# A change to a kernel

A Trainium2 kernel in Tile. Each change is traced through the code before it is run; then its result is given, and at the end why.

## The reference

~~~python
import jax, jax.numpy as jnp
from jax import lax
import numpy as np
D_MODEL = 1024
BATCH = 1
SEQ = 1024
DEPTH = 1
DEC_BATCH = 1
DEC_SEQ = 32
PAST_LEN = 512
CHUNK = 64
C_CONV = D_MODEL // 2
CONV_WIDTH = 31
N_HEADS = 8
HEAD_DIM = 64
D_ATTN = N_HEADS * HEAD_DIM
D_FF = 4 * D_MODEL
Q_BLOCK = 128
LN_EPS = 1e-5
ATTN_SCALE = HEAD_DIM ** -0.5
NEG_INF = -1e30
DN_ALPHA = (2 * DEPTH) ** 0.25
DN_BETA = (8 * DEPTH) ** -0.25
OFF_GLU = 0
OFF_Q = OFF_GLU + 2 * C_CONV
OFF_K = OFF_Q + D_ATTN
OFF_V = OFF_K + D_ATTN
OFF_F = OFF_V + D_ATTN
OFF_G = OFF_F + N_HEADS
D_IN = OFF_G + 2 * D_MODEL
kernel_name = "conformer_conv_fox_gated_hybrid_step"
def _layer_norm(x, g, b):
    xf = x.astype(jnp.float32)
    mu = jnp.mean(xf, axis=-1, keepdims=True)
    var = jnp.mean(jnp.square(xf - mu), axis=-1, keepdims=True)
    y = (xf - mu) * lax.rsqrt(var + LN_EPS) * g.astype(jnp.float32) + b.astype(jnp.float32)
    return y.astype(x.dtype)
def _in_proj(x, w_in, b_f):
    bsz, t, _ = x.shape
    p = jnp.einsum('btd,de->bte', x, w_in)
    u = p[..., OFF_GLU:OFF_GLU + C_CONV] * jax.nn.sigmoid(p[..., OFF_GLU + C_CONV:OFF_Q])
    q = p[..., OFF_Q:OFF_K].reshape(bsz, t, N_HEADS, HEAD_DIM)
    k = p[..., OFF_K:OFF_V].reshape(bsz, t, N_HEADS, HEAD_DIM)
    v = p[..., OFF_V:OFF_F].reshape(bsz, t, N_HEADS, HEAD_DIM)
    logf = jax.nn.log_sigmoid(p[..., OFF_F:OFF_G].astype(jnp.float32) + b_f.astype(jnp.float32))
    g_conv = jax.nn.sigmoid(p[..., OFF_G:OFF_G + D_MODEL])
    g_attn = jax.nn.sigmoid(p[..., OFF_G + D_MODEL:D_IN])
    return u, q, k, v, logf, g_conv, g_attn
def _conv_branch(u_ext, w_dw, b_dw, ln_g, ln_b, w_out):
    y = lax.conv_general_dilated(
        u_ext, w_dw[:, None, :].astype(u_ext.dtype), window_strides=(1,), padding='VALID',
        dimension_numbers=('NWC', 'WIO', 'NWC'), feature_group_count=C_CONV)
    y = jax.nn.silu(_layer_norm(y + b_dw, ln_g, ln_b))
    return jnp.einsum('btc,cd->btd', y, w_out)
def _fox_attend(q, k, v, cq, ck, q_pos, k_pos):
    s = jnp.einsum('bqhd,bkhd->bhqk', q, k).astype(jnp.float32) * ATTN_SCALE
    bias = jnp.swapaxes(cq, 1, 2)[:, :, :, None] - jnp.swapaxes(ck, 1, 2)[:, :, None, :]
    mask = k_pos[None, :] <= q_pos[:, None]
    s = jnp.where(mask, s + bias, NEG_INF)
    p = jax.nn.softmax(s, axis=-1)
    return jnp.einsum('bhqk,bkhd->bqhd', p.astype(v.dtype), v)
def _fox_prompt(q, k, v, logf):
    bsz, t = q.shape[:2]
    c = jnp.cumsum(logf, axis=1)
    k_pos = jnp.arange(t)
    def block(i):
        start = i * Q_BLOCK
        qb = lax.dynamic_slice_in_dim(q, start, Q_BLOCK, axis=1)
        cb = lax.dynamic_slice_in_dim(c, start, Q_BLOCK, axis=1)
        return _fox_attend(qb, k, v, cb, c, start + jnp.arange(Q_BLOCK), k_pos)
    o = lax.map(block, jnp.arange(t // Q_BLOCK))
    return jnp.moveaxis(o, 0, 1).reshape(bsz, t, D_ATTN)
def _fox_sample(q, k, v, logf, cache_k, cache_v, cache_logf):
    bsz, t = q.shape[:2]
    past = cache_k.shape[1]
    k_all = jnp.concatenate([cache_k, k], axis=1)
    v_all = jnp.concatenate([cache_v, v], axis=1)
    c = jnp.cumsum(jnp.concatenate([cache_logf.astype(jnp.float32), logf], axis=1), axis=1)
    o = _fox_attend(q, k_all, v_all, c[:, past:], c, past + jnp.arange(t), jnp.arange(past + t))
    return o.reshape(bsz, t, D_ATTN)
def _tail(x, y_conv, o_attn, g_conv, g_attn, w_attn_out, w_o, ln1_g, ln1_b, w_up, w_down, ln2_g, ln2_b):
    y_attn = jnp.einsum('bte,ed->btd', o_attn, w_attn_out)
    mix = jnp.einsum('btd,de->bte', g_conv * y_conv + g_attn * y_attn, w_o)
    x1 = _layer_norm(DN_ALPHA * x + mix, ln1_g, ln1_b)
    h = jnp.square(jax.nn.relu(jnp.einsum('btd,df->btf', x1, w_up)))
    return _layer_norm(DN_ALPHA * x1 + jnp.einsum('btf,fd->btd', h, w_down), ln2_g, ln2_b)
def setup_inputs(seed: int = 0) -> dict:
    key = jax.random.key(seed)
    ks = jax.random.split(key, 24)
    f32 = jnp.float32
    def nrm(k, shape, scale):
        return jax.random.normal(k, shape, f32) * scale
    return {
        "x_prompt": nrm(ks[0], (BATCH, SEQ, D_MODEL), 1.0),
        "x_sample": nrm(ks[1], (DEC_BATCH, DEC_SEQ, D_MODEL), 1.0),
        "cache_conv": nrm(ks[2], (DEPTH, DEC_BATCH, CONV_WIDTH - 1, C_CONV), 0.5),
        "cache_k": nrm(ks[3], (DEPTH, DEC_BATCH, PAST_LEN, N_HEADS, HEAD_DIM), 1.0),
        "cache_v": nrm(ks[4], (DEPTH, DEC_BATCH, PAST_LEN, N_HEADS, HEAD_DIM), 1.0),
        "cache_logf": jax.nn.log_sigmoid(3.0 + nrm(ks[5], (DEPTH, DEC_BATCH, PAST_LEN, N_HEADS), 1.0)),
        "w_in": nrm(ks[6], (DEPTH, D_MODEL, D_IN), D_MODEL ** -0.5),
        "b_f": 3.0 + nrm(ks[7], (DEPTH, N_HEADS), 0.5),
        "w_dw": nrm(ks[8], (DEPTH, CONV_WIDTH, C_CONV), CONV_WIDTH ** -0.5),
        "b_dw": nrm(ks[9], (DEPTH, C_CONV), 0.02),
        "ln_conv_g": 1.0 + nrm(ks[10], (DEPTH, C_CONV), 0.02),
        "ln_conv_b": nrm(ks[11], (DEPTH, C_CONV), 0.02),
        "w_conv_out": nrm(ks[12], (DEPTH, C_CONV, D_MODEL), C_CONV ** -0.5),
        "w_attn_out": nrm(ks[13], (DEPTH, D_ATTN, D_MODEL), D_ATTN ** -0.5),
        "w_o": nrm(ks[14], (DEPTH, D_MODEL, D_MODEL), DN_BETA * D_MODEL ** -0.5),
        "ln1_g": 1.0 + nrm(ks[15], (DEPTH, D_MODEL), 0.02),
        "ln1_b": nrm(ks[16], (DEPTH, D_MODEL), 0.02),
        "w_up": nrm(ks[17], (DEPTH, D_MODEL, D_FF), D_MODEL ** -0.5),
        "w_down": nrm(ks[18], (DEPTH, D_FF, D_MODEL), DN_BETA * D_FF ** -0.5),
        "ln2_g": 1.0 + nrm(ks[19], (DEPTH, D_MODEL), 0.02),
        "ln2_b": nrm(ks[20], (DEPTH, D_MODEL), 0.02),
    }
def reference(x_prompt, x_sample, cache_conv, cache_k, cache_v, cache_logf,
              w_in, b_f, w_dw, b_dw, ln_conv_g, ln_conv_b, w_conv_out, w_attn_out, w_o,
              ln1_g, ln1_b, w_up, w_down, ln2_g, ln2_b):
    xp, xs = x_prompt, x_sample
    conv_p, k_p, v_p, lf_p = [], [], [], []
    conv_s, k_s, v_s, lf_s = [], [], [], []
    hist = CONV_WIDTH - 1
    for l in range(DEPTH):
        u, q, k, v, logf, gc, ga = _in_proj(xp, w_in[l], b_f[l])
        u_ext = jnp.pad(u, ((0, 0), (hist, 0), (0, 0)))
        y_conv = _conv_branch(u_ext, w_dw[l], b_dw[l], ln_conv_g[l], ln_conv_b[l], w_conv_out[l])
        o_attn = _fox_prompt(q, k, v, logf)
        xp = _tail(xp, y_conv, o_attn, gc, ga, w_attn_out[l], w_o[l],
                   ln1_g[l], ln1_b[l], w_up[l], w_down[l], ln2_g[l], ln2_b[l])
        conv_p.append(u_ext[:, -hist:])
        k_p.append(k)
        v_p.append(v)
        lf_p.append(logf)
        u, q, k, v, logf, gc, ga = _in_proj(xs, w_in[l], b_f[l])
        u_ext = jnp.concatenate([cache_conv[l].astype(u.dtype), u], axis=1)
        y_conv = _conv_branch(u_ext, w_dw[l], b_dw[l], ln_conv_g[l], ln_conv_b[l], w_conv_out[l])
        o_attn = _fox_sample(q, k, v, logf, cache_k[l], cache_v[l], cache_logf[l])
        xs = _tail(xs, y_conv, o_attn, gc, ga, w_attn_out[l], w_o[l],
                   ln1_g[l], ln1_b[l], w_up[l], w_down[l], ln2_g[l], ln2_b[l])
        conv_s.append(u_ext[:, -hist:])
        k_s.append(k)
        v_s.append(v)
        lf_s.append(logf)
    return (xp, xs,
            jnp.stack(conv_p), jnp.stack(k_p), jnp.stack(v_p), jnp.stack(lf_p),
            jnp.stack(conv_s), jnp.stack(k_s), jnp.stack(v_s), jnp.stack(lf_s))
_drawn_inputs = setup_inputs
def setup_inputs(seed=0):
    import zlib
    import numpy as np
    out = dict(_drawn_inputs(seed))
    spreads = {}
    factors = {'cache_logf': 54.624,
     'b_dw': 8.0,
     'ln_conv_g': 23.718,
     'ln_conv_b': 24.564,
     'ln1_g': 2.745,
     'ln1_b': 2.741,
     'ln2_g': 8.194,
     'ln2_b': 8.374,
     'cache_k': 3.655}
    for name, (base, spread) in spreads.items():
        noise = np.random.default_rng([zlib.crc32(name.encode()), seed]).standard_normal(out[name].shape)
        drawn = base * np.exp(spread * noise) if base else spread * noise
        out[name] = __import__('jax').numpy.asarray(drawn.astype(out[name].dtype))
    for name, factor in factors.items():
        out[name] = (out[name] * factor).astype(out[name].dtype)
    return out
~~~

## The kernel

This version passes the check below. Parts that the changes do not touch are left out, as marked.

~~~python
from itertools import chain
from contextlib import ExitStack, contextmanager
import numpy as np
import concourse.bass as bass
from concourse import mybir
from concourse._compat import with_exitstack
F32 = mybir.dt.float32
F32R = mybir.dt.float32r
BF16 = mybir.dt.bfloat16
AF = mybir.ActivationFunctionType
ALU = mybir.AluOpType
AX = mybir.AxisListType
PSUM = bass.MemoryType.PSUM
P = 128
D = 1024
SEQ = 1024
DEC = 32
T = SEQ + DEC
NCH = 3
CH = T // NCH
PAST = 512
NKS = PAST + DEC
# ... lines 23 to 25 left out
H = 8
DH = 64
D_FF = 4096
# ... lines 29 to 31 left out
KD = D // P
NJ = C_CONV // P
UE = HIST + SEQ + HIST + DEC
NC = SEQ + HIST + DEC
CC = NC // 3
NT = SEQ // P
FB = 4
NFB = D_FF // P // FB
RW = 1040
VW = 260
RB = 4
RAWB = 4
GA = 6
# ... lines 45 to 47 left out
YM = 2
# ... lines 49 to 52 left out
GB = 2
ROWS = range(NT)
MUS = "n2"
SBIAS = 0
VBIAS = 1000
RBIAS = 1000
KM = 3
PSUB = (0, 2)
# ... lines 61 to 72 stand in the diff
PRM = {}
NPRM = 0
for _name, _w in (("w_dw", NJ * WID), ("b_dw", NJ), ("lcg", NJ), ("lcb", NJ), ("l1g", KD),
                  ("l1b", KD), ("l2g", KD), ("l2b", KD), ("bf", H)):
    PRM[_name] = NPRM
    NPRM += _w
class Issue:
    def __init__(self, nc):
        self.nc = nc
        self.t = dict.fromkeys(("pe", "act", "dve", "pool", "dma"), 0.0)
        self.at, self.free, self.last = {}, {}, {}
        self.background = []
        self.filler, self.quota = [], 0.0
# ... lines 86 to 174 left out
    def dma(self, out, in_, queue=None):
        self.run("dma", max(450, Issue.size(out) * out.shape[0] * 4 / 360), [out], [in_])
        out, in_ = (t.bitcast(F32) if t.dtype == F32R else t for t in (out, in_))
        (queue or self.nc.sync).dma_start(out, in_)
# ... lines 179 to 181 left out
        self.nc.tensor.matmul(ps, lhsT=w, rhs=x, start=start, stop=stop)
# ... lines 183 to 185 left out
    def act(self, out, in_, func, bias=None, **kw):
        aps = [] if bias is None else [bias]
        self.run("act", self.size(in_) * 0.81 + (62 if self.psum(in_) else 103) + 93 * len(aps),
                 [out] + [v for k, v in kw.items() if k == "accum_out"], [in_] + aps)
        if bias is not None:
            kw["bias"] = bias
        self.nc.scalar.activation(out, in_, func, **kw)
# ... lines 193 to 195 left out
    def tt(self, out, a, b, op, eng="dve"):
        n = self.size(out)
        self.run(eng, n * 1.01 + 80 if eng == "dve" else n * 1.97 + 150, [out], [a, b])
        (self.nc.vector if eng == "dve" else self.nc.gpsimd).tensor_tensor(out, a, b, op)
# ... lines 200 to 211 left out
    def tile(self, shape, dtype, name, tag=None, bufs=1):
        if tag is None:
            return self.pool.tile(shape, dtype, name=name)
        t = self.pool.tile(shape, dtype, name=name, tag=tag, bufs=bufs)
        used = self.used.setdefault(tag, [])
        used.append(t.tensor.name)
        if len(used) > bufs:
            self.issue.free[used[-1]] = self.issue.last.get(used[-1 - bufs], 0.0) + 60
        return t
def col(t, k):
    return t[:, k * P:(k + 1) * P]
def f32(t):
    return t.bitcast(F32)
@with_exitstack
def hybrid_layer(ctx: ExitStack, tc, io):
    nc = tc.nc
    I = Issue(nc)
    dma, mm, act, cp, tt, ts, stt = I.dma, I.mm, I.act, I.cp, I.tt, I.ts, I.stt
    ADD, SUB, MUL, MAX, MIN = ALU.add, ALU.subtract, ALU.mult, ALU.max, ALU.min
# ... lines 231 to 237 left out
    chunks = [slice(c * CH, (c + 1) * CH) for c in range(NCH)]
    qk_s = {n: tc.dram_tile([H * DH, T], F32, name=f"{n}_s") for n in ("qh", "ql", "kh", "kl")}
    v_s = tc.dram_tile([H, P, NT, P], F32, name="v_s")
    vn_s = tc.dram_tile([H, DEC, P], F32, name="vn_s")
    c_s = tc.dram_tile([4, P, P], F32, name="c_s")
    g_s = tc.dram_tile([16, P, T], F32, name="g_s")
# ... lines 244 to 250 stand in the diff
    eps = const.tile([P, 1], F32, name="eps")
    nc.gpsimd.memset(eps, EPS)
    tiny = const.tile([P, 1], F32, name="tiny")
    act(tiny, eps, AF.Sigmoid)
    def par(name, j):
        return prm[:, PRM[name] + j:PRM[name] + j + 1]
    plan = [io["w_in"][m] for j in range(NJ) for m in (NJ + j, j)]
    plan += [io["w_v"][half, g] for half in range(2) for g in range(2)]
    plan += [io["w_in"][m + j] for j in range(4) for m in (8, 12)]
    plan += [io["w_in"][16 + m] for m in range(16)]
# ... lines 261 to 267 stand in the diff
    held = dict(raw=0, parts=0)
    kept = {NWO + m: lambda m=m: [row(7 + m + n, f"{x}_wo{m}") for n, x in enumerate(("whi", "wlo"))] for m in range(1, KD, 2)}
    class Weights:
        def __init__(self):
            self.raw, self.parts, self.taken, self.done, self.halves = [], [], 0, 0, 0
            self.engine, self.limit = "dve", NWO + 1
        def load(self):
            i = len(self.raw)
            held["raw"] += 1
            self.raw.append(ring.tile([P, RW // 2], F32, tag="raw", bufs=RAWB, name=f"raw{i}"))
            w = plan[i // 2]
            n = w.shape[1] // 2
            dma(self.raw[i][:, :n], w[:, i % 2 * n:(i % 2 + 1) * n])
        def split(self):
            i = self.halves
            self.halves += 1
            if i % 2 == 0:
                if i // 2 in kept:
                    self.parts.append(kept[i // 2]())
                else:
                    held["parts"] += 1
                    self.parts.append([ring.tile([P, RW], F32R, tag=x, bufs=RB, name=f"{x}{i // 2}") for x in ("whi", "wlo")])
            n = plan[i // 2].shape[1] // 2
            hi, lo = (t[:, i % 2 * n:(i % 2 + 1) * n] for t in self.parts[-1])
            raw = self.raw[i][:, :n]
# ... lines 293 to 303 left out
        def take(self):
            self.ahead()
            i = self.taken
            while self.halves < 2 * i + 2:
                if len(self.raw) == self.halves:
                    self.load()
                self.split()
            self.taken += 1
            return self.parts[i]
# ... lines 313 to 316 left out
    class Sums:
        def __init__(self, units):
            self.units, self.n, self.raw, self.sums, self.src, self.parts, self.pool = units, -5, {}, {}, {}, {}, None
        def load(self, u, i):
            if u < len(self.units):
                t = ring.tile([P, RW // 2], F32, tag="raw", bufs=RAWB, name=f"sraw{u}_{i}")[:, :512]
                dma(t, self.units[u][i])
                self.raw[u, i] = t
# ... lines 325 to 328 left out
        def step(self):
# ... lines 330 to 332 left out
            if u < len(self.units):
                raw = [self.raw.get((u, i)) for i in range(4)]
# ... lines 335 to 344 left out
                if (n + 5) % 2 == 0:
                    self.tiles = [ring.tile([P, RW], F32R, tag=x, bufs=RB, name=f"s{x}{n + 5}") for x in ("whi", "wlo")]
# ... lines 347 to 356 left out
    W = Weights()
# ... lines 358 to 360 left out
    I.always = W.ahead
    def mm3(ps, terms, late=False, low=False):
        order = [(0, i, j) for i in range(len(terms)) for j in range(3)]
        if late:
            order.sort(key=lambda o: o[2] == 2)
        if low:
            order.sort(key=lambda o: o[2] == 1)
        n = len(order)
        for s, (_, i, j) in enumerate(order):
            wh, wl, xh, xl = terms[i]
            mm(ps, wl if j == 2 else wh, xl if j == 1 else xh, s == 0, s == n - 1)
            if s % (8 if low else 6) == (7 if low else 5) and s < n - 1:
                yield False
        yield True
    def dense(ps, terms, late=False):
        for _ in mm3(ps, terms, late):
            I.service()
    xp = ctx.enter_context(pool("x"))
    def row(i, name, dtype=F32R):
        return xp.tile([P, T], dtype, tag=f"x{i}", bufs=1, name=name)
    xh = [row(k, f"xh{k}") for k in range(KD)]
# ... lines 382 to 388 stand in the diff
            parts = {}
            for c in range(NCH):
                if c not in parts:
                    two = range(c, NCH) if split and c == NCH - 2 else (c,)
                    for b in two:
                        ps = banks(f"g{m}_{b}")[:, :CH]
                        parts[b] = ps, mm3(ps, on_x(w, b), low=len(two) > 1)
                    if len(two) > 1:
                        for b in two:
                            for _ in range(2):
                                next(parts[b][1])
                                yield None
                        xh_read()
                ps, steps = parts[c]
                for last in steps:
                    if not last:
# ... lines 405 to 411 stand in the diff
    with pool("conv") as pv_, pool("a") as pa, pool("pa", space=PSUM) as psa:
        num = [0]
        def bank(name):
            num[0] += 1
            return psa.tile([P, 512], F32, tag="acc", bufs=8, name=f"ps_{name}_{num[0]}")
        def x_stream():
            raw = []
            def issue():
                i = len(raw)
                if i < 4 * NCH:
                    r = pa.tile([P, 2, CH], F32, tag="xr", bufs=XB, name=f"xr{i}")
                    dma(r, io["x"][2 * (i % 4):2 * (i % 4) + 2, :, chunks[i // 4]].rearrange("k p t -> p k t"))
                    raw.append(r)
            W.load()
            issue()
            W.load()
            for _ in range(XB - 1):
                issue()
                if len(raw) == 4:
                    W.load()
                    W.load()
            W.split()
# ... lines 434 to 449 left out
        ps = bank("warm")[:, :256]
        for _ in range(WARM):
# ... lines 452 to 500 left out
        def conv():
# ... lines 502 to 509 left out
            tiles = [[ca[j][:, cs] for j in range(NJ)] for cs in blocks]
# ... lines 511 to 520 left out
            for c in range(3):
# ... lines 522 to 524 left out
                sq = []
                for i, t in enumerate(tiles[c]):
                    tt(t, t, mu, SUB)
                    sq.append(pv_.tile([P, CC], F32, tag="lnsq", bufs=4, name=f"sq{i}_c{c}"))
# ... lines 529 to 619 left out
        for half in range(2):
            ws = [W.take() for g in range(2)]
            for t in range(9):
                tk = slice(t * P, (t + 1) * P) if t < 8 else slice(T - P, T)
                ps = bank("v")[:, :VW]
                terms = []
# ... lines 626 to 638 left out
                hs = slice(4 * half, 4 * half + 4)
# ... lines 640 to 648 left out
        for m in range(4):
            for name in "qk":
# ... lines 651 to 665 left out
                W.drop()
        for _ in gates(range(GA), bank, pa, "sig", 4):
            I.service()
        I.flush()
    yr = {t: [] for t in ("sh", "sl", "oh", "ol")}
    yw, yc, folded = [], [], []
    def load_o(k):
        for i, t in enumerate(("oh", "ol")):
            yr[t].append(row(8 + 3 * i + k, f"y{t}{k}"))
            dma(yr[t][k], o_s[i][k * P:(k + 1) * P, :])
    def y_terms(b, m, c):
        w = yw[m]
        return [(col(w[0], 4 * b + k), col(w[1], 4 * b + k), h[:, chunks[c]], l[:, chunks[c]])
                for k, (h, l) in enumerate(zip(yr["so"[b] + "h"], yr["so"[b] + "l"]))]
    W.engine = "pool"
    ctx_g = ExitStack()
    pg = ctx_g.enter_context(pool("g", side="right"))
    last_o = [pg.tile([P, T], F32R, name=f"yo{x}3") for x in "hl"]
    g_rows = {}
    def load_gates(m, where, bufs):
        g_rows[m] = [where.tile([P, T], F32, tag=f"gr{i}", bufs=bufs, name=f"yg{i}_{m}") for i in range(2)]
        for i in range(2):
# ... lines 688 to 757 stand in the diff
            def rows(name):
                return qk_s[name][hr, new].rearrange("(n p) t -> p n t", n=2)
            dma(heads(k1)[0:DH, :, PAST:], rows("kh"))
            dma(heads(k1)[DH:P, :, PAST:], rows("kh"))
            dma(heads(k2)[0:DH, :, PAST:], rows("kl"))
            dma(sqv[0][0:DH], rows("qh"))
            dma(sqv[0][DH:P], rows("ql"))
            dma(sqv[1][0:DH], rows("qh"))
            for n in range(2):
                dma(k2[DH:DH + 2, n * NKS:n * NKS + PAST].rearrange("s (t i) -> s t i", i=P), crows[0][2 * g + n, :, 8:12, :])
            dma(heads(k2)[DH:DH + 2, :, PAST:], crows[0][hs, :, 12, 0:DEC].rearrange("h s i -> s h i"))
            dma(sqv[1][DH + 2:DH + 4], crows[1][hs, :, 12, 0:DEC].rearrange("h s i -> s h i"))
            vv = v.rearrange("p (n t) e -> p n t e", n=2)
            dma(vv[0:DEC, :, 4, :], vn_s[hs].rearrange("h p e -> p h e"))
            raw = pb.tile([P, 2, PAST], F32, tag="ckr", bufs=1, name=f"ckr{g}")
            dma(raw, io["cache_k"][hs].rearrange("h p t -> p h t"))
            rv = pb.tile([P, 2, 4, DH], F32, tag="cvr", bufs=1, name=f"cvr{g}")
            dma(rv, io["cache_v"][hs].rearrange("h p t e -> p h t e"))
            def parts():
                kh = heads(k1)[:, :, 0:PAST]
                for n in range(2):
                    yield [raw]
                    cp(kh[:, n, :], raw[:, n, :])
                    tt(heads(k2)[0:DH, n, 0:PAST], raw[0:DH, n, :], f32(kh[0:DH, n, :]), SUB, "pool")
                for n in range(2):
                    yield [rv]
                    cp(vv[:, n, 0:4, 0:DH], rv[:, n])
# ... lines 785 to 796 stand in the diff
            if n < len(units):
                kind, h = units[n]
                loaded[n] = (load_head if kind == "prompt" else load_cached)(h, n)
        def softmax_a(ps, n, tag):
            mn = pb.tile([P, 1], F32, tag="mn", bufs=4, name=f"mn_{tag}")
            I.run("dve", n * 1.01 + 80, [mn], [ps])
            nc.vector.tensor_reduce(mn, ps, axis=AX.X, op=MIN)
            p = pb.tile([P, SEQ], F32, tag="p", bufs=3, name=f"p_{tag}")[:, :n]
            rs = pb.tile([P, 1], F32, tag="rs", bufs=4, name=f"rs_{tag}")
# ... lines 806 to 810 left out
        def fold(pv, n, tag, outs, parts=1, into=None):
            at = 0 if into is None else into[0]
            pr = slice(at, at + DH)
            a, b = (pb.tile([P, 256], F32, tag=x, bufs=1, name=f"{x}_{tag}")[pr, :parts * n] for x in ("oa", "ob"))
            act(a, pv[0:DH, :parts * n], AF.Copy)
            act(b, pv[DH:P, :parts * n], AF.Copy)
# ... lines 817 to 833 left out
        class Rows:
            def __init__(self, ops, h, r, pair):
                self.ops, self.h, self.r, self.pair, self.n = ops, h, r, pair, (r + 1) * P
            def scores(self):
                k1, k2, q1, q2, _ = self.ops
# ... lines 839 to 887 left out
        class Stream:
            def __init__(self, ops, g):
                self.ops, self.g = ops, g
            def scores(self):
                k1, k2, q1, q2, _ = self.ops
# ... lines 893 to 906 left out
            def turn(self):
# ... lines 908 to 911 left out
                for dst, k0, k1 in ((t[:, 0], 0, 4), (t[:, 1, 0:1], 4, 5)):
                    pt = psb.tile([P, 4, P], F32, tag="tr", bufs=2, name=f"ps_str{g}_{k0}")
                    I.fill(p, pt)
                    for kt in range(k0, k1):
                        r = min(P, NKS - kt * P)
                        I.tr(pt[0:r, kt - k0, :], p[:, kt * P:kt * P + r], ident)
                    src = pt[0:r, 0:k1 - k0, 0:2 * DEC]
                    hi, lo = dst[0:r, :, 0:2 * DEC], dst[0:r, :, 2 * DEC:]
                    act(hi, src, AF.Copy)
                    self.rest.append((lo, src, f32(hi)))
            def values(self):
# ... lines 923 to 925 left out
                out = pv[:, 0:4 * DEC].rearrange("p (i n q) -> p n i q", i=2, n=2)
                for n in range(2):
                    for kt in range(5):
                        r = P if kt < 4 else DEC
                        x = self.t[kt].rearrange("p (i n q) -> p n i q", i=2, n=2)[0:r, n]
                        mm(out[:, n], v[0:r, 5 * n + kt, :], x, kt == 0, kt == 4)
# ... lines 932 to 938 stand in the diff
                    load(n + 1)
                    yield Stream(ops, h)
                    continue
                for i, r in enumerate(ROWS):
                    if i % 2 == 0:
                        pair = []
                    if i == 2:
                        load(n + 1)
# ... lines 947 to 949 left out
        I.quota = Q0
        for a0 in chain(work(), (None,) * 3):
            I.quota += ((16 - GA + YM / 2) * 12 - Q0) / (H * NT + H // 2)
# ... lines 953 to 974 left out
    cblocks = [slice(b * CB, (b + 1) * CB) for b in range(NB)]
    num = [0]
    bank_pool, ln_pool = [None], [None]
# ... lines 978 to 989 left out
    def tmp(tag, bufs, name):
        return ln_pool[0].tile([P, LNW], F32, tag=tag, bufs=bufs, name=name)
    def run_sum(cs, m, s, tag, eng="dve"):
# ... lines 993 to 1016 left out
    def norm_out(cs, tag, s, emit, need=()):
        turned.append(False)
        return norm_steps(cs, tag, s, emit, [s, *need], len(turned) - 1)
    def norm_steps(cs, tag, s, emit, need, nth):
        n = cs.stop - cs.start
        tiles = [a[:, cs] for a in acc]
# ... lines 1023 to 1028 left out
        total, sq = None, []
# ... lines 1030 to 1048 left out
    with pool("ps1", space=PSUM) as bank_pool[0]:
        yo = [cbank("yo", "mu", 2)[:, :CB]]
        with pool("y") as py:
# ... lines 1052 to 1070 left out
            for n, (m, b) in enumerate(order):
                if b == 0 and 0 < m < KD - 2:
                    load_gates(m + 2, py, 2)
                while first and len(ahead) < (5 if n < YM * NB else 1):
# ... lines 1075 to 1077 left out
                    ps = cbank("yc")[:, :CB]
                    dense(ps, y_part(0, fm, cblocks[fb]))
                    ahead.append(ps)
                ps = yo.pop() if yo else cbank("yo", "mu", 2)[:, :CB]
                dense(ps, y_part(1, m, cblocks[b]))
                prod = [g[:, cblocks[b]] for g in g_rows[m]]
                for g in prod:
                    act(g, g, AF.Sigmoid)
                tt(prod[0], yc[m][:, cblocks[b]] if m < YM else ahead.pop(0), prod[0], MUL)
                tt(prod[1], ps, prod[1], MUL)
                tt(prod[0], prod[0], prod[1], ADD)
                if merged:
                    split(*merged.pop())
                merged.append((prod[0], m, b))
                if b == NB - 1:
                    W.drop()
            split(*merged.pop())
        ctx_g.close()
        acc = [row(m, f"acc{m}", F32) for m in range(KD)]
        xt = {}
        W.limit, W.engine = NPLAN, "dve"
# ... lines 1099 to 1107 stand in the diff
                if i < len(xorder):
                    m, b = xorder[i]
                    xrs.append(tmp("xr", 3, f"xr2_{i}"))
                    dma(xrs[-1], io["x"][m, :, cblocks[b]])
            tl, th = {}, {}
            step_b = const.tile([P, 4], F32, name="step_b")
            tt(step_b, prm[:, PRM["l1b"] + 4:PRM["l1b"] + 8], prm[:, PRM["l1b"]:PRM["l1b"] + 4], SUB)
            def combine():
                for n, i in enumerate((2, 1, 3, 4)):
                    tl[i] = [row(8 + 2 * n + k, f"tl{i}_{k}") for k in range(2)]
                t1, t2 = slice(0, 2 * CB), slice(2 * CB, T)
                late = []
                def second():
                    while late:
                        i, k, t, hi = late.pop(0)
                        tt(tl[i][k // 2][:, k % 2 * 2 * CB:(k % 2 + 1) * 2 * CB], t, f32(hi), SUB)
                def put(i, k, t, m, cs):
                    if m not in th:
                        th[m] = row(m, f"th{m}")
                    act(th[m][:, cs], t, AF.Copy)
# ... lines 1128 to 1152 left out
            for group in GROUPS:
                sums = {}
                for m in range(KD):
                    again = m in wk
                    w = wk[m] if again else W.take()
                    for b in group:
                        load_x(taken + 2)
                        taken += 1
                        ps = cbank("o")[:, :CB]
                        dense(ps, [(col(w[0], k), col(w[1], k), *mt[b].both(k)) for k in range(KD)])
                        stt(acc[m][:, cblocks[b]], xrs.pop(0), ALPHA, ps, MUL, ADD)
# ... lines 1164 to 1170 stand in the diff
                    xt[b] = xc
                    def emit(m, rstd, tiles, xc=xc, b=b):
                        stt(tiles[m], tiles[m], par("l1g", m), rstd, MUL, MUL)
                        for m in range(max(m - 1, 0), m if m < KD - 1 else KD):
                            t = tiles[m]
                            hi, lo = xc.both(m)
                            act(hi, t, AF.Identity, bias=par("l1b", m))
# ... lines 1178 to 1189 stand in the diff
                        second_half()
            halves = []
            def second_half():
                sp, r, f, b = halves.pop(0)
                tt(sp[:, 1, :], r, f32(sp[:, 0, :]), SUB)
                dma(hp_s[f][:, :, cblocks[b]], sp)
            order = [(f, b) for b in ORDER for f in range(4)] + [(f, b) for f in range(4, 2 * NPL) for b in ORDER]
            sums = combine()
            for n, (f, b) in enumerate(order):
                if len(ws) == f:
                    ws.append(W.take())
                I.finish(x1_norm[b])
                if n >= len(order) - NB:
                    for i in ((0, 1, 2, 3), (), (), ())[n - len(order)]:
                        S.load(0, i)
                    for _ in range((0, 1, 2, 2)[n - len(order)]):
# ... lines 1206 to 1223 stand in the diff
            for _ in sums:
                pass
            while pending:
                rest()
            second_half()
            I.flush()
    def grid(ap):
# ... lines 1231 to 1234 left out
    def product(name, terms):
        ps = pair_bank(name)
        for s, half in enumerate(terms):
            out = ps[:, s, :CB]
            for n, (wh, wl, h, l) in enumerate(half):
                mm(out, wh, h, n == 0, False)
                mm(out, wh, l, False, False)
                mm(out, wl, h, False, n == len(half) - 1)
        return ps[:, :, :CB]
    def x_op(i):
        def get(s, k):
            t1, t2 = cblocks[s], cblocks[2 + s]
            if i in (0, 1, 5):
                return xt[s if i < 2 else 2 + s].both(k if i == 0 else k + 4)
# ... lines 1249 to 1255 stand in the diff
        kind, *at = places[i]
        if kind == "quad":
            return [quad(at[0], x, at[1], f"{name}_").rearrange("p k t -> p (k t)") for x in "hl"]
        if kind == "row":
            return [row(14 + n, f"{name}_{n}") for n in range(2)]
        where = pw if at[0] < 2 else pd
        return [where.tile([P, T], F32R, tag=f"own{at[0]}{n}", bufs=1, name=f"{name}_{n}") for n in range(2)]
    def load_h():
        n = len(loaded)
        if n < 7 * NKB:
            u = unit(f"hu{n}", n % 12)
            for s in range(2):
# ... lines 1268 to 1276 stand in the diff
        def hidden(name):
            return ph.tile([P, 2, CB], F32, tag="r", bufs=8, name=name)
        def parts(r, dst, name, order):
            sp = []
            def first():
                sp.append(ph.tile([P, 2, 2, CB], F32R, tag="sp", bufs=4, name=name))
                act(sp[0].rearrange(order)[:, 0], r, AF.Copy)
            def second():
                hi, lo = (sp[0].rearrange(order)[:, i] for i in range(2))
                tt(lo, r, f32(hi), SUB)
                dma(dst, sp[0] if order.startswith("p s") else sp[0].rearrange("p h s x -> p h (s x)"))
            return first, second
        def operands(name, rs, dst):
            r11, r12, r21, r22 = rs
            t3 = []
            def less(a, b):
                return lambda: tt(a, a, b, SUB)
            def third():
                t3.append(ph.tile([P, 2, CB], F32, tag="t3", bufs=1, name=f"t3_{name}"))
                tt(t3[0], r22, r12, SUB)
# ... lines 1297 to 1320 left out
        for p in PAIRS:
# ... lines 1322 to 1341 left out
            rs, kb, fp = [r11, r12, r21, r22], p // 2 - (NFB - NKB), p % 2
# ... lines 1343 to 1358 left out
            t = pd.tile([P, 2 * CB], F32, tag="x1r", bufs=2, name=f"x1r{m}_{cs.start}")
# ... lines 1360 to 1390 left out
        extra, wd, pw = iter(()), [], None
        pair_bank("skip")
        for kb in range(NKB):
            if kb == 1:
                extra = residual()
            for g in range(2):
                end = kb == NKB - 1 and g == 1
                if end:
                    extra = chain(combined(0), combined(1))
                    x1s = {q: x1_half(2 * q + 1, half2) for q in range(2)}
                for i in range(7):
                    wh, wl = S.step()
                    next(extra, None)
                    if steps:
                        for f in steps.pop(0):
                            f()
                    elif pw is None:
# ... lines 1408 to 1410 left out
                        pd = ctx_d.enter_context(pool("d"))
                    u = loaded[7 * kb + i]
                    for n in range(2):
                        q = 2 * g + n
                        ps = product(f"d{i}", [[(col(wh, 2 * n + f), col(wl, 2 * n + f), u[s][:, 2 * f * CB:(2 * f + 1) * CB],
                                                 u[s][:, (2 * f + 1) * CB:(2 * f + 2) * CB]) for f in range(2)] for s in range(2)])
                        v = total(q, i).rearrange("p (s x) -> p s x", s=2)
                        if kb == 0:
                            act(v, ps, AF.Copy)
                        else:
# ... lines 1421 to 1428 stand in the diff
                        W.limit = NPLAN + (1, 1.5, 1.5, 2, 3, 4, 4)[i]
                        W.ahead()
        for _ in range(4):
            wd.append(W.take())
        for _ in extra:
            pass
        x1s.update({q: x1_half(2 * q + 1, half2) for q in (2, 3)})
        for _ in chain(combined(2), combined(3)):
            pass
# ... lines 1438 to 1440 left out
    ln_pool[0] = ctx.enter_context(pool("l2"))
    LNW, LNQ = max(TAIL), 3
    W.limit = len(plan)
    def output(cs, new=False):
        n = cs.stop - cs.start
        if new:
            out = [row(8 + k, f"out{k}", F32)[:, :2 * n].rearrange("p (k t) -> p k t", k=2) for k in range(4)]
        def emit(m, rstd, tiles):
            t = tiles[m]
# ... lines 1450 to 1469 left out
    def down_first(cs, tiles):
        ps = [cbank("dn")[:, :cs.stop - cs.start] for _ in range(tiles)]
        parts = [mm3(p, down_terms(m, cs)) for m, p in enumerate(ps)]
# ... lines 1473 to 1480 left out
    for i, cs in enumerate(tail):
# ... lines 1482 to 1498 left out
    tiles = [a[:, cs] for a in acc]
    nth, sq, var, s, held_ps = len(turned), [], None, None, {}
# ... lines 1501 to 1532 left out
    ps = cbank("var_last", "var", 1)[:, :n]
# ... lines 1534 to 1539 left out
    early, late = RDVE
# ... lines 1541 to 1553 left out
def _laid_out(inputs):
    a = {n: np.asarray(v) for n, v in inputs.items()}
    c = np.ascontiguousarray
    def tiles(w):
# ... lines 1558 to 1569 left out
    r["w_o"] = tiles(a["w_o"][0])
# ... lines 1571 to 1588 left out
def kernel(**inputs):
# ... lines 1590 to 1593 left out
    arrays, io = {}, {}
    for name, a in _laid_out(inputs).items():
        arrays[f"in_{name}_dram"] = a
        io[name] = nc.dram_tensor(f"in_{name}_dram", a.shape, F32, kind="ExternalInput").ap()
    for name, shape in _OUTS:
        io[name] = nc.dram_tensor(f"out_{name}_dram", shape, F32, kind="ExternalOutput").ap()
# ... lines 1600 to 1615 left out
~~~

## The check

Each version is built for the chip and then run in the instruction-level simulator with its race detector on. The run must end, and the outputs must be finite and agree with the reference within bounds. A version can fail by a data race, a semaphore race, a deadlock, NaN or inf, wrong values, a read of memory that it has not written, or a refusal by the build. The simulator fills memory that was never written with NaN and refuses most reads of bytes that still belong to an earlier tile. Tile gives a tile its slot at its first write; tiles of one tag take their slots in the order in which the code first writes them, while other ready work may be reordered; a deadlock over slots is found when the kernel is built.

## Change 1, to the kernel above

~~~diff
--- before.py
+++ after.py
@@ -61,12 +61,14 @@
 SPOOL = (4, 5)
 RSUB = (3, 4, 5, 6, 7)
 RDVE = ((0, 1), (2,))
-TAIL = (384, 384, 288)
+TAIL = (352, 352, 352)
 CB = T // 4
 NB = 4
 GROUPS = ((0, 2), (1,), (3,))
 ORDER = (0, 2, 1, 3)
 NPL = 3
+NLATE = 4
+WO_AGAIN = (0, 6)
 PAIRS = (*range(4, 15), 3, 15)
 NKB = 6
 NMARGIN = 2000.0
@@ -244,7 +246,7 @@
     s_s = [tc.dram_tile([NJ, P, T], F32, name=f"s{i}_s") for i in range(2)]
     x1_s = tc.dram_tile([KD, P, T], F32, name="x1_s")
     h_s = [[tc.dram_tile([P, 2, 2, 2, CB], F32, name=f"h{b}_{i}_s") for i in range(7)] for b in range(NKB)]
-    hp_s = [tc.dram_tile([P, 2, T], F32, name=f"hp{i}_s") for i in range(4 * (NFB - NKB))]
+    hp_s = [tc.dram_tile([P, T] if i < NLATE else [P, 2, T], F32, name=f"hp{i}_s") for i in range(4 * (NFB - NKB))]
     o_s = [tc.dram_tile([H * DH, T], F32, name=f"o{i}_s") for i in range(2)]
     ident = const.tile([P, P], F32, name="ident")
     prm = const.tile([P, NPRM], F32, name="prm")
@@ -261,7 +263,7 @@
     plan += [io["w_y"][m] for m in range(KD)]
     NWO = len(plan)
     plan += [io["w_o"][m] for m in range(KD)]
-    plan += [io["w_o"][m] for _ in range(2) for m in (0, 6)]
+    plan += [io["w_o"][m] for _ in range(2) for m in WO_AGAIN]
     plan += [io["w_up"][f] for f in range(2 * NPL)]
     NPLAN = len(plan)
     plan += [io["w_down"][fb, og] for og in range(4) for fb in range(NFB - NKB)]
@@ -382,7 +384,7 @@
     xl = [row(KD + k, f"xl{k}") for k in range(KD)]
     def on_x(w, c, rows=None):
         return [(col(w[0], k), col(w[1], k), xh[k][:, chunks[c]], xl[k][:, chunks[c]]) for k in range(KD)]
-    def gates(tiles, banks, staging, tag, bufs, xh_read=None, queue=None):
+    def gates(tiles, banks, staging, tag, bufs, xh_read=None):
         for m in tiles:
             w = W.take()
             split = xh_read is not None and m == tiles[-1]
@@ -405,7 +407,7 @@
                         yield None
                 g = staging.tile([P, CH], F32, tag=tag, bufs=bufs, name=f"gt{m}_{c}")
                 act(g, ps, AF.Copy)
-                dma(g_s[m, :, chunks[c]], g, queue)
+                dma(g_s[m, :, chunks[c]], g)
                 if c == NCH - 1:
                     W.drop()
                 yield None
@@ -688,70 +690,39 @@
             dma(g_rows[m][i], g_s[KD * i + m])
     with pool("b") as pb, pool("pb", space=PSUM) as psb:
         k2s, q2s = [], []
-        for i in range(2):
+        def constants(i):
             k2 = pb.tile([P, 2 * NKS], F32R, name=f"k2_{i}")
-            nc.vector.memset(f32(k2[DH:P, :]), 1.0)
+            nc.gpsimd.memset(f32(k2[DH:P, :]), 1.0)
             q2 = pb.tile([P, SEQ], F32R, name=f"q2_{i}")
             nc.gpsimd.memset(f32(q2[DH:P, :]), 0.0)
-            dma(q2[DH:DH + 2, :], k2[DH:DH + 2, 0:SEQ])
+            nc.gpsimd.memset(f32(q2[DH:DH + 2, :]), 1.0)
             k2s.append(k2)
             q2s.append(q2)
-        sq = [pb.tile([P, 2 * (P + DEC)], F32R, name=f"sq{i}") for i in range(2)]
-        sqv = [t.rearrange("p (n x) -> p n x", n=2)[:, :, 0:DEC] for t in sq]
-        sq1, sq2 = ([t[:, 0:P], t[:, P:2 * P]] for t in sq)
-        for t in sq:
-            nc.gpsimd.memset(f32(t), 0.0)
-        dma(sqv[1][DH:DH + 2], k2s[0][DH:DH + 2, 0:2 * DEC].rearrange("p (n x) -> p n x", n=2))
         crows = [c_s[2 * i:2 * i + 2].rearrange("s (t h) i -> h s t i", h=H) for i in range(2)]
         new = slice(SEQ, T)
         def bbank(name):
             return psb.tile([P, 512], F32, tag="acc", bufs=2, name="ps_" + name)
-        def load_s():
-            for i, t in enumerate(("sh", "sl")):
-                for k in range(4):
-                    yr[t].append(row(4 * i + k, f"y{t}{k}"))
-            for cs in chunks:
-                for k in range(4):
-                    for i, t in enumerate(("sh", "sl")):
-                        dma(yr[t][k][:, cs], s_s[i][k, :, cs])
-        def early():
-            for k in range(min(3, len(folded) // 2)):
-                load_o(k)
-            for m in range(YM):
-                yw.append(W.take())
-                yc.append(row(14 + m, f"yc{m}", F32))
-                for c in range(NCH):
-                    terms = y_terms(0, m, c)
-                    yield [t for t4 in terms for t in t4]
-                    ps = bbank(f"yc{m}_{c}")[:, :CH]
-                    for last in mm3(ps, terms):
-                        if not last:
-                            yield None
-                    act(yc[m][:, chunks[c]], ps, AF.Copy)
-                    yield None
-        I.filler.append([gates(range(GA, 16), bbank, pb, "g", GB, load_s, nc.scalar), None])
-        I.filler.append([early(), None])
         def load_head(h, i):
             hr = slice(h * DH, (h + 1) * DH)
-            k1 = pb.tile([P, 2 * NKS], F32R, tag="k1", bufs=2, name=f"k1_{h}")
-            q1 = pb.tile([P, SEQ], F32R, tag="q1", bufs=2, name=f"q1_{h}")
+            k1 = pb.tile([P, 2 * NKS], F32R, tag=f"k1{i % 2}", bufs=1, name=f"k1_{h}")
+            q1 = pb.tile([P, SEQ], F32R, tag=f"q1{h % 2}", bufs=1, name=f"q1_{h}")
             k2, q2 = k2s[i % 2], q2s[h % 2]
-            v = pb.tile([P, 10, P], F32R, tag="v", bufs=2, name=f"v_{h}")
-            dma(k1[0:DH, 0:SEQ], qk_s["kh"][hr, 0:SEQ])
-            dma(k1[DH:P, 0:SEQ], qk_s["kh"][hr, 0:SEQ])
-            queue = nc.scalar if h == 0 else None
+            v = pb.tile([P, 10, P], F32R, tag=f"v{i % 2}", bufs=1, name=f"v_{h}")
+            queue = nc.gpsimd if h == 0 else None
+            dma(k1[0:DH, 0:SEQ], qk_s["kh"][hr, 0:SEQ], queue)
+            dma(k1[DH:P, 0:SEQ], qk_s["kh"][hr, 0:SEQ], queue)
             dma(q1[0:DH], qk_s["qh"][hr, 0:SEQ], queue)
             dma(q1[DH:P], qk_s["ql"][hr, 0:SEQ], queue)
-            dma(k2[0:DH, 0:SEQ], qk_s["kl"][hr, 0:SEQ])
-            dma(k2[DH:DH + 2, 0:SEQ].rearrange("s (t i) -> s t i", i=P), crows[0][h, :, 0:NT, :])
+            dma(k2[0:DH, 0:SEQ], qk_s["kl"][hr, 0:SEQ], queue)
+            dma(k2[DH:DH + 2, 0:SEQ].rearrange("s (t i) -> s t i", i=P), crows[0][h, :, 0:NT, :], queue)
             dma(q2[0:DH], qk_s["qh"][hr, 0:SEQ], queue)
             dma(q2[DH + 2:DH + 4, :].rearrange("s (t i) -> s t i", i=P), crows[1][h, :, 0:NT, :], queue)
             dma(v[:, 0:NT, :], v_s[h])
             return k1, k2, q1, q2, v
         def load_cached(g, i):
-            k1 = pb.tile([P, 2 * NKS], F32R, tag="k1", bufs=2, name=f"sk1_{g}")
+            k1 = pb.tile([P, 2 * NKS], F32R, tag=f"k1{i % 2}", bufs=1, name=f"sk1_{g}")
             k2 = k2s[i % 2]
-            v = pb.tile([P, 10, P], F32R, tag="v", bufs=2, name=f"sv_{g}")
+            v = pb.tile([P, 10, P], F32R, tag=f"v{i % 2}", bufs=1, name=f"sv_{g}")
             hs, hr = slice(2 * g, 2 * g + 2), slice(2 * g * DH, 2 * (g + 1) * DH)
             def heads(t):
                 return t.rearrange("p (n x) -> p n x", n=2)
@@ -785,12 +756,46 @@
                     tt(vv[:, n, 0:4, DH:P], rv[:, n], f32(vv[:, n, 0:4, 0:DH]), SUB, "pool")
             I.add(parts(), "cached")
             return k1, k2, sq1, sq2, v
+        constants(0)
+        first_head = load_head(0, 0)
+        constants(1)
+        sq = [pb.tile([P, 2 * (P + DEC)], F32R, name=f"sq{i}") for i in range(2)]
+        sqv = [t.rearrange("p (n x) -> p n x", n=2)[:, :, 0:DEC] for t in sq]
+        sq1, sq2 = ([t[:, 0:P], t[:, P:2 * P]] for t in sq)
+        for t in sq:
+            nc.gpsimd.memset(f32(t), 0.0)
+        nc.gpsimd.memset(f32(sqv[1][DH:DH + 2]), 1.0)
+        def load_s():
+            for i, t in enumerate(("sh", "sl")):
+                for k in range(4):
+                    yr[t].append(row(4 * i + k, f"y{t}{k}"))
+            for cs in chunks:
+                for k in range(4):
+                    for i, t in enumerate(("sh", "sl")):
+                        dma(yr[t][k][:, cs], s_s[i][k, :, cs])
+        def early():
+            for k in range(min(3, len(folded) // 2)):
+                load_o(k)
+            for m in range(YM):
+                yw.append(W.take())
+                yc.append(row(14 + m, f"yc{m}", F32))
+                for c in range(NCH):
+                    terms = y_terms(0, m, c)
+                    yield [t for t4 in terms for t in t4]
+                    ps = bbank(f"yc{m}_{c}")[:, :CH]
+                    for last in mm3(ps, terms):
+                        if not last:
+                            yield None
+                    act(yc[m][:, chunks[c]], ps, AF.Copy)
+                    yield None
+        I.filler.append([gates(range(GA, 16), bbank, pb, "g", GB, load_s), None])
+        I.filler.append([early(), None])
         units = []
         for h in range(H):
             units.append(("prompt", h))
             if 2 <= h < 6:
                 units.append(("cached", h - 2))
-        loaded = {}
+        loaded = {0: first_head}
         def load(n):
             if n == len(units) - 1:
                 load_gates(0, pg, 1)
@@ -932,7 +937,6 @@
                 fold(pv, 2 * DEC, f"s{g}", [(slice(n * DEC, (n + 1) * DEC),
                                              (slice((2 * g + n) * DH, (2 * g + n + 1) * DH), new)) for n in range(2)], 2)
         def work():
-            load(0)
             for n, (kind, h) in enumerate(units):
                 ops = loaded.pop(n)
                 if kind == "cached":
@@ -1099,9 +1103,8 @@
         S.pool = ctx_s.enter_context(pool("s", side="right"))
         with pool("l1") as ln_pool[0]:
             LNW, LNQ = CB, 2
-            for n in range(2):
-                kept[NWO + 2 + 2 * n] = lambda n=n: [ln_pool[0].tile([P, T], F32R, tag=f"d{n}", bufs=2, name=f"{x}_wo{2 + 2 * n}")
-                                                     for x in ("whi", "wlo")]
+            for n, m in enumerate(m for m in range(0, KD, 2) if m not in WO_AGAIN):
+                kept[NWO + m] = lambda n=n, m=m: [ln_pool[0].tile([P, T], F32R, tag=f"d{n}", bufs=2, name=f"{x}_wo{m}") for x in ("whi", "wlo")]
             xrs = []
             xorder = [(m, b) for g in GROUPS for m in range(KD) for b in g]
             def load_x(i):
@@ -1164,7 +1167,7 @@
                         sums[b] = run_sum(cblocks[b], m, sums.get(b), f"n1_{b}")
                     if not again:
                         W.drop()
-                    if m not in (0, 6):
+                    if m not in WO_AGAIN:
                         wk[m] = w
                 for b in group:
                     xc = Big(f"x1_{b}", b)
@@ -1178,12 +1181,12 @@
                             dma(x1_s[m, :, cblocks[b]], t)
                             stt(lo, t, par("l1b", m), f32(hi), ADD, SUB)
                     x1_norm[b] = (I.add(norm_out(cblocks[b], f"n1_{b}", sums[b], emit), f"n1_{b}"))
-            ws, pending, held_r = [], [], []
+            ws, pending = [], []
             def rest():
                 if pending:
                     r, f, b = pending.pop(0)
                     act(r, r, AF.Square)
-                    sp = ln_pool[0].tile([P, 2, CB], F32R, tag="spp", bufs=3, name=f"spp{f}_{b}")
+                    sp = ln_pool[0].tile([P, 2, CB], F32R, tag="spp", bufs=2, name=f"spp{f}_{b}")
                     act(sp[:, 0, :], r, AF.Copy)
                     halves.append((sp, r, f, b))
                     if len(halves) > 1:
@@ -1206,18 +1209,16 @@
                         S.step()
                 ps = cbank("up")[:, :CB]
                 dense(ps, [(col(ws[f][0], k), col(ws[f][1], k), *xt[b].both(k)) for k in range(KD)])
-                if n < 16:
-                    if n % 4 == 0:
-                        held_r.append(ln_pool[0].tile([P, T], F32, tag=f"d{n // 8}", bufs=2, name=f"r{n}"))
-                    r = held_r[-1][:, n % 4 * CB:(n % 4 + 1) * CB]
+                r = tmp("rp", 5, f"r{f}_{b}")
+                act(r, ps, AF.Relu)
+                if f < NLATE:
+                    dma(hp_s[f][:, cblocks[b]], r)
                 else:
-                    r = tmp("rp", 3, f"r{f}_{b}")
-                act(r, ps, AF.Relu)
-                pending.append((r, f, b))
+                    pending.append((r, f, b))
                 if n >= 12:
                     for _ in range(2):
                         next(sums, None)
-                for _ in range(0 if n < 8 else 1 if 12 <= n < 16 or n > 18 else 2):
+                if len(pending) > 1:
                     rest()
                 if b == ORDER[-1]:
                     W.drop()
@@ -1249,7 +1250,7 @@
             n = {2: 2, 3: 1, 4: 3, 6: 4}[i]
             return {1: th[k][:, t2], 2: th[4 + k][:, t2], 3: th[k][:, t1], 4: th[4 + k][:, t1]}[n], tl[n][k // 2][:, (k % 2 * 2 + s) * CB:(k % 2 * 2 + s + 1) * CB]
         return get
-    loaded, hs = {}, []
+    loaded, hs = {}, {}
     places = [("quad", 2 + n, 0) for n in range(2)] + [("quad", n, half) for half in range(2) for n in range(2)]
     places += [("quad", 2 + n, 1) for n in range(2)] + [("row",)] + [("own", n) for n in range(3)]
     def unit(name, i):
@@ -1268,9 +1269,27 @@
                 dma(u[s], h_s[n // 7][n % 7][:, s].rearrange("p f h x -> p (f h x)"))
             loaded[n] = u
     def load_hs(f, i):
-        hs.append(unit(f"hs{f}", i))
+        hs[f] = unit(f"hs{f}", i)
         for n in range(2):
             dma(hs[f][n], hp_s[f][:, n, :])
+    def late_hs():
+        last = []
+        for f in range(NLATE):
+            hs[f] = unit(f"hs{f}", 6 + f)
+            parts = [[t[:, n * 2 * CB:(n + 1) * 2 * CB] for t in hs[f]] for n in range(2)]
+            raw = [pd.tile([P, 2 * CB], F32, tag="x1r", bufs=2, name=f"hr{f}_{n}") for n in range(2)]
+            if last:
+                tt(*last.pop(), SUB)
+            for n in range(2):
+                dma(raw[n], hp_s[f][:, n * 2 * CB:(n + 1) * 2 * CB])
+            yield
+            for n in range(2):
+                act(raw[n], raw[n], AF.Square)
+                act(parts[n][0], raw[n], AF.Copy)
+            tt(parts[0][1], raw[0], f32(parts[0][0]), SUB)
+            last.append((parts[1][1], raw[1], f32(parts[1][0])))
+            yield
+        tt(*last.pop(), SUB)
     with pool("ps2", space=PSUM) as psd:
         ctx_h, ctx_d = ExitStack(), ExitStack()
         ph = ctx_h.enter_context(pool("h"))
@@ -1421,8 +1440,13 @@
                             tt(v, ps, v, ADD)
                     if g == 1 or kb == 0 and i == 0:
                         load_h()
-                    if kb == NKB - 1 and g == 0 and 0 < i < 6:
-                        load_hs(i - 1, 5 + i)
+                    if (kb, g, i) == (NKB - 2, 1, 3):
+                        extra = chain(extra, late_hs())
+                    if (kb, g, i) == (NKB - 1, 0, 6):
+                        for _ in extra:
+                            pass
+                        for f in range(NLATE, 5):
+                            load_hs(f, 6 + f)
                     if end:
                         if 0 < i < 4:
                             load_hs(4 + i, i - 1)
~~~

### Trace

1. The hunks in order.
 - `TAIL` becomes (352, 352, 352); `NLATE = 4` and `WO_AGAIN = (0, 6)` appear.
 - `hp_s[0..3]` shrink to [P, T].
 - `plan` takes (0, 6) by name.
 - `gates` loses `queue`, so its store goes to sync.
 - Pool "b": `constants(i)` does all fills on gpsimd, two DMA fills of ones become memsets, and tags k1, q1, v become pairs with bufs=1.
 - Head 0 loads before `constants(1)`, mostly on the gpsimd queue; `load(0)` goes and `loaded` starts with unit 0.
 - `kept` is written as a filtered loop.
 - In the up phase "spp" goes 3 to 2, "rp" 3 to 5, `held_r` goes, and f < 4 stores raw relu.
 - `hs` becomes a dict; `late_hs` squares and splits f 0..3; the trigger points move.

2. `TAIL`. 3 × 352 = 1056 = T, so the columns are covered once. A PSUM slice of 352 fp32 fits one 512-word bank. Where `new` holds, `row(8 + k)[:, :2 * n]` takes 704 of 1056 columns. The last piece is 704..1055 and still contains the boundary at 1024 (320 prompt columns, 32 new ones). `LNW` falls from 384 to 352. The code that cuts the last piece is left out; the printed lines take `n` from `cs`.

3. `constants`. Who writes the ones? `nc.gpsimd.memset(f32(q2[DH:P, :]), 0.0)` then `nc.gpsimd.memset(f32(q2[DH:DH + 2, :]), 1.0)`. The second overlaps the first, and two Pool instructions run in order per core; each core owns fixed partitions, and 64..65 belong to the same core in both. Tile also records the write-after-write. All targets are SBUF, legal for GpSimd. Rows 66..67 of q2 are then loaded from `crows[1]`, rows 68..127 stay 0, and k2's rows 66..127 stay 1. These are the values the removed DMA gave.

4. `sqv[1][DH:DH + 2]` covers columns 0..31 and 160..191 of `sq[1]`, partitions 64..65. The removed DMA wrote 2 × 32 ones there from k2. The memset follows the zero fill of all of `sq`, and `load_cached` later writes partitions 66..67 of the same view and the q rows below. Same bytes, same value.

5. Early head. Do `k2s[0]`, `q2s[0]`, `crows` exist when `load_head(0, 0)` runs? `constants(0)` appends both, and `crows` is defined above it. `qk_s` and `v_s` are sources filled under the earlier pools, ended by `I.flush()`; Tile tracks DRAM tiles, so the loads wait. A gpsimd DMA is SWDGE, and `dma` bitcasts F32R on both sides to F32, so nothing is cast. The writer of `c_s` is in left-out lines; between the old and new call sites the printed code only defines functions, queues generators lazily, or fills constants. Closed.

6. Slots with split tags. Units are h0, h1, h2, c0, h3, c1, h4, c2, h5, c3, h6, h7, numbered 0..11. Unit 0 writes k10 and v0, unit 1 k11 and v1, unit 2 returns to k10. With one tag and bufs=2 the same tile replaced the same predecessor. `q1` alternates by h, as it did. Could a load sit on sync in front of a gate store and cause a cycle? Tile's scheduler gives the load a slot only when the old tile's accessors have finished, so the load follows them; for its data the gate store depends only on its `act`. `chain(work(), ...)` starts at `loaded.pop(0)`, which finds `first_head`; `load(n + 1)` supplies the rest. No key is missing.

7. `kept`. The filter over 0, 2, 4, 6 leaves 2 and 4, with n = 0 and 1, bound as lambda defaults. Keys NWO+2 and NWO+4 and tags d0, d1 match the old lines.

8. Up phase by hand. `order` has 24 entries. n = 0..15 have f 0..3: `act(r, ps, AF.Relu)` then a store of [P, 264] to `hp_s[f][:, cblocks[b]]`, matching shapes. n = 16: `pending` has one, no `rest`. n = 17: `rest` handles n = 16, one half waits. n = 18: `rest` handles 17, then `second_half` handles 16. After n = 23, one pending entry is drained, its `rest` drains the preceding half, and the final `second_half` takes the last. The live r tiles are three against five slots. "spp" live tiles are two: `sp` k reuses the slot of k−2, whose DMA is already emitted. Space: +2 × 1056 bytes for rp, −2112 for spp, net zero. Weights f 0..3 are dropped at n = 12..15, f 4 and 5 at b = 3, as `ORDER[-1]` says.

9. `late_hs` timing. Places 6..9 were last held by h units 30..33, read in kb 4 at i = 2..5; their last reads come with g = 1. The chain is appended at (4, 1, 3) after that product. If `residual` is already exhausted, the first step runs at (4, 1, 4), taking place 6; f 1 at (4, 1, 6) takes place 7, after unit 31's read at (4, 1, 3); f 2 at (5, 0, 1), f 3 at (5, 0, 3). Units 32 and 33 are finished by then. A longer `residual` only delays the sequence. At (5, 0, 6) all of `extra` is run, then f 4 takes place 10, whose unit 34 ended at (4, 1, 6). `end` replaces `extra` only at (5, 1, 0). No step is discarded.

10. `late_hs` contents. T halves are 528 wide, and `parts[n]` is (hi half, lo half). Each raw half is squared, copied to hi as F32R, and subtracted to lo: the same operations the old `rest` and `second_half` did. The suspicion is the "x1r" tag with two slots: f 1's loads reuse f 0's raws while lo for half 1 of f 0 is outstanding. `if last: tt(*last.pop(), SUB)` is emitted before those DMAs, and slots are given at first write, so the new load waits for that read. The last subtraction runs after the loop. `pd` exists, since `residual` at kb 1 uses it.

11. Are the consumers served? `hs` keys are 0..3 from `late_hs`, 4 from `load_hs`, and 5..7 from `load_hs(4 + i, i - 1)` with i = 1..3. `load_hs` reads `[:, n, :]` only for f ≥ 4, where `hp_s` keeps [P, 2, T]. f 4, 5 come from `second_half`; 6, 7 belong to pair 3, whose destination lines are left out but index above NLATE. The down-product reader of `hs` is left out; integer indexing works the same on a dict.

12. Weighing. No printed access lacks a writer, no slot order reverses, and space is unchanged where tags changed. The riskiest new access is the reuse of "x1r" between successive f in `late_hs`, closed by the subtraction emitted ahead of the new loads. The forecast is a pass, with residual doubt for the left-out tail and `hs` readers.

Verdict before the run: it passes the check (chance of passing: 83 in 100).

### Result

The version passed the check. It also gave the right result on a Trainium2 chip.

## Why change 1 passed

A near version gave wrong values:

~~~text
output 0 (1, 1024, 1024): relative error 1.166e-06 (under 2e-2 is asked for); farthest at (0, 779, 639): -4.5077056884765625 for -4.5077691078186035
output 1 (1, 32, 1024): relative error 6.623e-02 (under 2e-2 is asked for); farthest at (0, 7, 527): -8.108163833618164 for -5.766493320465088
output 2 (1, 1, 30, 512): relative error 4.173e-07 (under 2e-2 is asked for); farthest at (0, 0, 29, 474): 2.2207272052764893 for 2.2207298278808594
output 3 (1, 1, 1024, 8, 64): relative error 3.241e-07 (under 2e-2 is asked for); farthest at (0, 0, 612, 4, 9): 1.5232830047607422 for 1.5232855081558228
[cut]
~~~

From that version to this one:

~~~diff
--- before.py
+++ after.py
@@ -765,5 +765,5 @@
         for t in sq:
             nc.gpsimd.memset(f32(t), 0.0)
-        dma(sqv[1][DH:DH + 2], k2s[0][DH:DH + 2, 0:2 * DEC].rearrange("p (n x) -> p n x", n=2))
+        nc.gpsimd.memset(f32(sqv[1][DH:DH + 2]), 1.0)
         def load_s():
             for i, t in enumerate(("sh", "sl")):
~~~

The fragile place is the row pair of ones in the cached-head query operand `sqv[1]`. `load_cached` puts the gate cumulative rows into `k2[DH:DH + 2]`, so the matching query rows, partitions 64..65, must be 1.

In the kernel before the change, `dma(sqv[1][DH:DH + 2], k2s[0][DH:DH + 2, 0:2 * DEC]...)` ran before any head load, and `k2s[0]` still held its fill of 1.0; that order protected it. Change 1 moves `first_head = load_head(0, 0)` above this point, and that call writes `crows[0][h, :, 0:NT, :]` over `k2[DH:DH + 2, 0:SEQ]`. Tile keeps program order between that write and a later read, so the near version's copy took head 0's first 64 values per row. No printed line after the copy writes these bytes again, so the cached bias was scaled by c values: finite, ordered, wrong.

The message fits. Output 1, the sample, is off by 6.623e-02, while output 0 is at 1.166e-06, because prompt heads use `q2`, which has its own ones memset. The line `nc.gpsimd.memset(f32(sqv[1][DH:DH + 2]), 1.0)` reads no `k2`. The rule comes from the code: a copied constant is whatever its source holds at that point in program order.

The trace in hindsight. The forecast was right. Step 4 decided it: the memset writes the removed DMA's bytes with 1.0. It never asked what `k2s[0]` holds after the early load, so it missed why the replacement is required.

Step 3 is false in "each core owns fixed partitions": cores are counted from the operand's start partition. Both `q2` memsets start at 64, so core 0 serves 64..65 in both, and its conclusion stands because Tile also records the write-after-write. Step 4 skips that question for `sq[1]`: the zero fill starts at 0 (core 4 serves 64..65), the ones fill at 64 (core 0), so it too rests on Tile's dependency.

The other numbers recount correctly. The pass settles the doubts about the left-out tail and the `hs` readers for the simulator; the chip run was right too.

To carry over. When a load is moved ahead of setup code, check each later copy that uses the loaded buffer as a source of constants: it now copies the loaded data. Filling the destination directly removes that dependence.
